# A change to a kernel

A Trainium2 kernel in Tile for eight cores. Each change is traced through the code before it is run; then its result is given, and at the end why.

## The inputs

From the reference program:

~~~python
D_MODEL = 1024
BATCH = 1
SEQ = 512
DEPTH = 1
HEAD_DIM = 64
N_FOX_HEADS = 8
N_DIL_HEADS = 8
FOX_WIDTH = N_FOX_HEADS * HEAD_DIM
DIL_WIDTH = N_DIL_HEADS * HEAD_DIM
MIX_WIDTH = FOX_WIDTH + DIL_WIDTH
IN_WIDTH = 3 * FOX_WIDTH + N_FOX_HEADS + 3 * DIL_WIDTH
DILATION_PATTERNS = ((128, 1), (512, 4), (2048, 16))
Q_BLOCK = 128
RMS_EPS = 1e-6
NEG_INF = -1e30
PEER_HEADS = 8
PEER_NKEYS = 128
PEER_EXPERTS = PEER_NKEYS * PEER_NKEYS
PEER_TOPK = 16
PEER_QDIM = 256
PEER_HALF = PEER_QDIM // 2
PEER_CHUNK = 128
kernel_name = "hybrid_fox_dilated_peer_block"
_drawn_inputs = setup_float32
def setup_float32(seed: int = 0) -> dict:
    key = jax.random.key(0)
    ks = jax.random.split(key, 14)
    f32 = jnp.float32
    sd = D_MODEL ** -0.5
    x = jax.random.normal(ks[0], (BATCH, SEQ, D_MODEL), f32)
    norm1_g = 1.0 + 0.05 * jax.random.normal(ks[1], (DEPTH, D_MODEL), f32)
    w_in = jnp.concatenate([
        sd * jax.random.normal(ks[2], (DEPTH, D_MODEL, 3 * FOX_WIDTH), f32),
        0.1 * sd * jax.random.normal(ks[3], (DEPTH, D_MODEL, N_FOX_HEADS), f32),
        sd * jax.random.normal(ks[4], (DEPTH, D_MODEL, 3 * DIL_WIDTH), f32),
    ], axis=-1)
    b_forget = 3.0 + 0.1 * jax.random.normal(ks[5], (DEPTH, N_FOX_HEADS), f32)
    w_out = MIX_WIDTH ** -0.5 * jax.random.normal(ks[6], (DEPTH, MIX_WIDTH, D_MODEL), f32)
    norm2_g = 1.0 + 0.05 * jax.random.normal(ks[7], (DEPTH, D_MODEL), f32)
    peer_wq = sd * jax.random.normal(ks[8], (DEPTH, D_MODEL, PEER_HEADS * PEER_QDIM), f32)
    peer_subkeys = PEER_HALF ** -0.5 * jax.random.normal(ks[9], (DEPTH, PEER_HEADS, 2, PEER_NKEYS, PEER_HALF), f32)
    peer_u = sd * jax.random.normal(ks[10], (DEPTH, PEER_EXPERTS, D_MODEL), f32)
    peer_v = (PEER_HEADS ** -0.5) * jax.random.normal(ks[11], (DEPTH, PEER_EXPERTS, D_MODEL), f32)
    normf_g = 1.0 + 0.05 * jax.random.normal(ks[12], (D_MODEL,), f32)
    return {"x": x, "norm1_g": norm1_g, "w_in": w_in, "b_forget": b_forget, "w_out": w_out,
            "norm2_g": norm2_g, "peer_wq": peer_wq, "peer_subkeys": peer_subkeys,
            "peer_u": peer_u, "peer_v": peer_v, "normf_g": normf_g}
def setup_float32(seed=0):
    import zlib
    import numpy as np
    out = dict(_drawn_inputs(seed))
    spreads = {}
    factors = {'b_forget': 23.76}
    for name, (base, spread) in spreads.items():
        noise = np.random.default_rng([zlib.crc32(name.encode()), seed]).standard_normal(out[name].shape)
        drawn = base * np.exp(spread * noise) if base else spread * noise
        out[name] = __import__('jax').numpy.asarray(drawn.astype(out[name].dtype))
    for name, factor in factors.items():
        out[name] = (out[name] * factor).astype(out[name].dtype)
    return out
def setup_inputs():
    return {k: jnp.asarray(v).astype(jnp.bfloat16) for k, v in setup_float32(0).items()}
~~~

## The kernel

This version passes the check below.

~~~python
import contextlib
import numpy as np
import ml_dtypes
from concourse import bass, mybir
F32 = mybir.dt.float32
BF = mybir.dt.bfloat16
U32 = mybir.dt.uint32
ALU = mybir.AluOpType
ACTF = mybir.ActivationFunctionType
AX = mybir.AxisListType
GROUPS = [list(range(8))]
ALL = ("core_a", "core_b", "hbm")
EPS = 1e-6
BIG = 1e30
def input_shard_spec():
    return {
        "b_forget": (None, ALL),
        "peer_wq": (None, None, ALL),
        "peer_subkeys": (None, ALL, None, None, None),
        "peer_u": (None, ALL, None),
        "peer_v": (None, ALL, None),
    }
def _dil_tables():
    dist = 384 + np.arange(128)[:, None] - np.arange(512)[None, :]
    mult = ((dist <= 128).astype(np.int32) + (dist % 4 == 0) + (dist % 16 == 0)) * (dist >= 0)
    out = np.empty((8, 128, 512), np.float32)
    for h in range(8):
        bias = np.log(np.maximum(mult, 1)) - 2.0 ** (-(h + 1)) * dist
        out[h] = -np.where(mult > 0, bias, -BIG)
    return out.reshape(8 * 128, 512)
def kernel(tc, ins, outs):
    nc = tc.nc
    out = outs[0]
    bf = ml_dtypes.bfloat16
    eye = np.eye(128, dtype=np.float32)
    seli = (np.arange(128)[:, None] % 16 == np.arange(128)[None, :] % 16)
    iot8 = np.tile(np.repeat(np.arange(128), 8), (128, 1))
    sel32 = (np.arange(128)[:, None] % 32 == np.arange(128)[None, :] % 32)
    cbf = np.concatenate([eye, BIG * np.triu(np.ones((128, 128)), 1), seli, sel32], 1).astype(bf)
    c_iota = nc.inline_tensor(iot8.astype(bf), name="c_iota")
    c_bf = nc.inline_tensor(cbf, name="c_bf")
    cf = np.tile(np.arange(128), (128, 2)).astype(np.uint32).view(np.float32)
    c_f = nc.inline_tensor(cf, name="c_f")
    c_dil = nc.inline_tensor(_dil_tables(), name="c_dil")
    x = ins["x"][0]
    w_in = ins["w_in"][0]
    w_out = ins["w_out"][0]
    u_loc = ins["peer_u"][0]
    v_loc = ins["peer_v"][0]
    wq_loc = ins["peer_wq"][0]
    sk_loc = ins["peer_subkeys"][0, 0]
    sp = nc.sync.partition_id()
    with tc.sbuf_pool(name="const", bufs=1) as cp, tc.sbuf_pool(name="big", bufs=1) as bp, \
            tc.sbuf_pool(name="work", bufs=2) as wp, tc.sbuf_pool(name="ov", bufs=1) as ov, \
            tc.psum_pool(name="pst", bufs=2) as pst, tc.psum_pool(name="psa", bufs=3) as psa, tc.psum_pool(name="psu", bufs=1) as psu, \
            tc.psum_pool(name="psb", bufs=2) as psb:
        nc.scalar.preload_act_table_set("natural_log_exp_and_others")
        xs = [ov.tile([128, 2, 1024], BF, name=f"x_sb{h}", offset=32768 + 4096 * h) for h in range(2)]
        cbf_sb = cp.tile([128, 512], BF, name="cbf_sb")
        def load_x(t):
            nc.sync.dma_start(out=xs[t // 2][:, t % 2, :], in_=x[128 * t:128 * (t + 1), :])
        for t in range(4):
            load_x(t)
        nc.sync.dma_start(out=cbf_sb[:], in_=c_bf[:, :])
        ident, mask_sb = cbf_sb[:, 0:128], cbf_sb[:, 128:256]
        sel_sb = cbf_sb[:, 256:384]
        grows = cp.tile([24, 128], BF, name="grows")
        nc.gpsimd.dma_start(out=grows[0:8, :], in_=ins["norm1_g"][0].rearrange("(o p) -> o p", p=128))
        nc.gpsimd.dma_start(out=grows[8:16, :], in_=ins["norm2_g"][0].rearrange("(o p) -> o p", p=128))
        nc.gpsimd.dma_start(out=grows[16:24, :], in_=ins["normf_g"].rearrange("(o p) -> o p", p=128))
        bfor_b = cp.tile([128, 1], BF, name="bfor_b")
        nc.gpsimd.dma_start(out=bfor_b[:], in_=ins["b_forget"][0:1, :].broadcast_to([128, 1]))
        bfor = cp.tile([128, 1], F32, name="bfor")
        nc.gpsimd.tensor_copy(bfor[:], bfor_b[:])
        sel32 = cp.tile([128, 128], F32, name="sel32")
        nc.gpsimd.tensor_copy(sel32[:], cbf_sb[:, 384:512])
        w_sb = ov.tile([128, 8, 385], BF, name="w_sb", offset=57344)
        def load_w(i, c0, n):
            nc.sync.dma_start(out=w_sb[:, :, i:i + n],
                              in_=w_in[:, bass.ds(sp * n + c0, n)].rearrange("(o p) c -> p o c", p=128))
        load_w(128, 512, 64)
        load_w(192, 2056, 64)
        load_w(384, 1536, 1)
        load_w(0, 0, 64)
        load_w(64, 1544, 64)
        load_w(256, 1024, 64)
        load_w(320, 2568, 64)
        dil_sb = cp.tile([128, 512], F32, name="dil_sb")
        nc.sync.dma_start(out=dil_sb[:], in_=c_dil[bass.ds(sp * 128, 128), :])
        wo_sb = ov.tile([128, 8, 1024], BF, name="wo_sb", offset=98304)
        nc.sync.dma_start(out=wo_sb[0:64], in_=w_out[0:512, :].rearrange("(r p) d -> p r d", p=64))
        nc.sync.dma_start(out=wo_sb[64:128], in_=w_out[512:1024, :].rearrange("(r p) d -> p r d", p=64))
        xos = [bp.tile([32, 1024], BF, name=f"xo_sb{h}") for h in range(2)]
        for t in range(4):
            nc.sync.dma_start(out=xos[t // 2][16 * (t % 2):16 * (t % 2) + 16, :],
                              in_=x[bass.ds(sp * 16 + 128 * t, 16), :])
        u_sb = [ov.tile([128, 4, 1024], BF, name=f"u_sb{b}", offset=8192 * b) for b in range(4)]
        wq_sb = bp.tile([128, 8, 256], BF, name="wq_sb")
        sk_sb = bp.tile([128, 2, 128], BF, name="sk_sb")
        cf_sb = cp.tile([128, 256], F32, name="cf_sb")
        iotau_sb = cf_sb[:].bitcast(U32).rearrange("p (a b) -> p a b", a=2)
        gfb = cp.tile([16, 1024], BF, name="gfb")
        iota_sb = cp.tile([128, 128, 8], BF, name="iota_sb")
        def load_u(lo, hi, hold=None):
            for b in range(lo, hi):
                if hold is not None:
                    nc.gpsimd.tensor_copy(u_sb[b // 2][0:1, 2 * (b % 2), 0:1], hold)
                nc.sync.dma_start(out=u_sb[b // 2][:, 2 * (b % 2):2 * (b % 2) + 2, :],
                                  in_=u_loc[256 * b:256 * (b + 1), :].rearrange("(i p) d -> p i d", p=128))
        epsc = cp.tile([128, 1], F32, name="epsc")
        nc.vector.memset(epsc[:], EPS)
        warm = cp.tile([128, 512], BF, name="warm")
        nc.vector.memset(warm[:], 0.0)
        def warm_up(n):
            wps = psb.tile([128, 512], F32, name="wps", tag="psb")
            for _ in range(n):
                last = nc.tensor.matmul(wps[:], lhsT=warm[:, 0:128], rhs=warm[:], start=True, stop=True)
            return last
        warm_up(9)
        def rms_rstd(dst, ssq, n):
            nc.scalar.activation(dst, ssq, ACTF.Ln, bias=epsc[0:n, :], scale=1.0 / 1024)
            nc.scalar.activation(dst, dst, ACTF.Exp, scale=-0.5)
        def norm1(h):
            xn = ov.tile([128, 2, 1024], BF, name=f"xn{h}", offset=40960 + 4096 * h)
            tps = [(psb if h and d else psa).tile([128, 4, 2, 128], BF, name="tp", tag="psb" if h and d else "psa")
                   for d in range(2)]
            for tl in range(2):
                xt = xs[h][:, tl, :]
                junk = ov.tile([128, 1024], BF, name="junk", offset=65536 + 2048 * (2 * h + tl))
                ss = cp.tile([128, 2], F32, name=f"ss{h}{tl}")
                rstd = cp.tile([128, 1], F32, name=f"rstd{h}{tl}")
                nc.scalar.activation(junk[:, 0:512], xt[:, 0:512], ACTF.Square, accum_out=ss[:, 0:1])
                nc.vector.tensor_tensor_reduce(out=junk[:, 512:1024], in0=xt[:, 512:1024], in1=xt[:, 512:1024],
                                               scale=1.0, scalar=0.0, op0=ALU.mult, op1=ALU.add,
                                               accum_out=ss[:, 1:2])
                nc.vector.tensor_tensor(out=ss[:, 0:1], in0=ss[:, 0:1], in1=ss[:, 1:2], op=ALU.add)
                rms_rstd(rstd[:], ss[:, 0:1], 128)
                nc.vector.tensor_scalar(out=xn[:, tl, :], in0=xt, scalar1=rstd[:], scalar2=None, op0=ALU.mult)
                for d in range(8):
                    nc.tensor.transpose(tps[d // 4][:, d % 4, tl, :], xn[:, tl, 128 * d:128 * d + 128], ident)
            return tps
        def evac_g(dst, ps, d, act):
            if act:
                nc.scalar.activation(dst, ps, ACTF.Copy, scale=gT[:, d:d + 1])
            else:
                nc.vector.tensor_scalar(out=dst, in0=ps, scalar1=gT[:, d:d + 1], scalar2=None, op0=ALU.mult)
        xnTs = [ov.tile([128, 8, 256], BF, name=f"xnT{h}", offset=49152 + 4096 * h) for h in range(2)]
        def evac1(h, tps):
            for d in range(8):
                evac_g(xnTs[h][:, d, :], tps[d // 4][:, d % 4].rearrange("p t c -> p (t c)"), d, d // 4)
        qTs = [bp.tile([128, 256], BF, name=f"qT{h}") for h in range(2)]
        kTs = [bp.tile([128, 256], BF, name=f"kT{h}") for h in range(2)]
        def proj_qk(h, i, dst):
            ps = psb.tile([128, 256], F32, name="ps_qk", tag="psb")
            for d in range(8):
                nc.tensor.matmul(ps[:], lhsT=w_sb[:, d, 128 * i:128 * i + 128], rhs=xnTs[h][:, d, :],
                                 start=(d == 0), stop=(d == 7))
            if i == 0:
                nc.scalar.activation(dst[:], ps[:], ACTF.Copy, scale=-0.125)
            else:
                nc.vector.tensor_copy(dst[:], ps[:])
        cb = cp.tile([128, 512], F32, name="cb")
        def forget(h):
            z_ps = psu.tile([128, 256], F32, name="z_ps", tag="psu")
            for d in range(8):
                nc.tensor.matmul(z_ps[:], lhsT=w_sb[:, d, 384:385].broadcast_to([128, 128]), rhs=xnTs[h][:, d, :],
                                 start=(d == 0), stop=(d == 7))
            az = wp.tile([128, 256], F32, name="az", bufs=1)
            zm = wp.tile([128, 256], F32, name="zm", bufs=1)
            nc.scalar.activation(az[:], z_ps[:], ACTF.Abs, bias=bfor[:])
            nc.vector.tensor_scalar(out=zm[:], in0=z_ps[:], scalar1=bfor[:], scalar2=0.0, op0=ALU.add, op1=ALU.min)
            nc.scalar.activation(az[:], az[:], ACTF.Exp, scale=-1.0)
            nc.scalar.activation(az[:], az[:], ACTF.Ln, bias=1.0)
            nc.vector.tensor_tensor_scan(out=cb[:, 256 * h:256 * h + 256], data0=zm[:], data1=az[:],
                                         initial=cb[:, 255:256] if h else 0.0, op0=ALU.add, op1=ALU.subtract)
        vaug = bp.tile([128, 4, 2, 65], BF, name="vaug")
        nc.gpsimd.memset(vaug[:, :, :, 64:65], 1.0)
        def proj_v(h):
            v_ps = psb.tile([128, 2, 128], F32, name="v_ps", tag="psb")
            for t in range(2):
                for d in range(8):
                    last = nc.tensor.matmul(v_ps[:, t, :], lhsT=xnTs[h][:, d, 128 * t:128 * t + 128],
                                     rhs=w_sb[:, d, 256:384], start=(d == 0), stop=(d == 7))
            nc.vector.tensor_copy(vaug[:, 2 * h:2 * h + 2, :, 0:64], v_ps[:].rearrange("p t (a b) -> p t a b", a=2))
            return last
        def pin(after):
            return tc.issue_after(after.ins) if after is not None else contextlib.nullcontext()
        def scores(qb, hd, after=None):
            W = 128 * (qb + 1)
            pr = slice(64 * hd, 64 * hd + 64)
            s_ps = psa.tile([128, 512], F32, name="s_ps", tag="psa")
            lq = qTs[qb // 2][pr, 128 * (qb % 2):128 * (qb % 2) + 128]
            with pin(after):
                if qb > 1:
                    nc.tensor.matmul(s_ps[:, 0:256], lhsT=lq, rhs=kTs[0][pr, :], start=True, stop=True)
                k0 = 256 * (qb // 2)
                last = nc.tensor.matmul(s_ps[:, k0:W], lhsT=lq, rhs=kTs[qb // 2][pr, 0:W - k0], start=True,
                                        stop=(hd == 1))
                if hd == 0:
                    last = nc.tensor.matmul(s_ps[:, W - 128:W], lhsT=ident, rhs=mask_sb, start=False, stop=True)
            return s_ps, last
        os_ = [bp.tile([128, 2, 128], BF, name=f"o_sb{h}") for h in range(2)]
        def att_p(qb, hd, s_ps, after=None):
            W = 128 * (qb + 1)
            s_sb = wp.tile([128, 512], F32, name="s_sb", bufs=3)
            nm = wp.tile([128, 1], F32, name="nm", bufs=4)
            bias = cb[:, 0:W] if hd == 0 else dil_sb[:, 512 - W:512]
            nc.vector.tensor_tensor_reduce(out=s_sb[:, 0:W], in0=s_ps[:, 0:W], in1=bias, scale=1.0, scalar=3e38,
                                           op0=ALU.add, op1=ALU.min, accum_out=nm[:])
            p_sb = wp.tile([128, 512], BF, name="p_sb", bufs=4)
            with pin(after):
                nc.scalar.activation(p_sb[:, 0:W], s_sb[:, 0:W], ACTF.Exp, bias=nm[:], scale=-1.0)
            return p_sb
        def att_t(qb, p_sb, after=None):
            W = 128 * (qb + 1)
            pt_ps = pst.tile([128, 512], BF, name="pt_ps", tag="pst")
            with pin(after):
                for kb in range(qb + 1):
                    last = nc.tensor.transpose(pt_ps[:, 128 * kb:128 * kb + 128], p_sb[:, 128 * kb:128 * kb + 128],
                                               ident)
            pT = wp.tile([128, 512], BF, name="pT", bufs=3)
            (nc.any if qb < 2 else nc.vector).tensor_copy(pT[:, 0:W], pt_ps[:, 0:W])
            return pT, last
        def att_o(qb, hd, pT, after=None):
            o_ps = psu.tile([128, 65], F32, name="o_ps", tag="psu")
            with pin(after):
                for kb in range(qb + 1):
                    last = nc.tensor.matmul(o_ps[:], lhsT=pT[:, 128 * kb:128 * kb + 128], rhs=vaug[:, kb, hd, :],
                                            start=(kb == 0), stop=(kb == qb))
            rz = wp.tile([128, 1], F32, name="rz", bufs=4)
            nc.vector.reciprocal(rz[:], o_ps[:, 64:65])
            nc.vector.tensor_scalar(out=os_[qb // 2][:, qb % 2, 64 * hd:64 * hd + 64], in0=o_ps[:, 0:64],
                                    scalar1=rz[:], scalar2=None, op0=ALU.mult)
            return last
        mxs = [ov.tile([16, 8, 2, 128], BF, name=f"mx{h}", offset=40960 + 4096 * h) for h in range(2)]
        xgs = [ov.tile([128, 2, 1024], BF, name=f"xg{h}", offset=49152 + 4096 * h) for h in range(2)]
        hs = [bp.tile([128, 256], F32, name=f"h_sb{h}") for h in range(2)]
        xn2s = [bp.tile([32, 1024], BF, name=f"xn2{h}") for h in range(2)]
        def e1(h):
            mx = mxs[h]
            with tc.collective(replica_groups=GROUPS, shared_outs=[mx[:]], sems=1, stream=f"e1{h}") as cc:
                inc = cc.remote_dma_broadcast_einops(mx[:], os_[h][:], remote_sem=cc.sems[0],
                                                     rearrange="R (S p) t h -> S p R t h")
                cc.wait_inc(cc.sems[0], inc, acquire=[mx[:]])
        def mix_t(h, after=None):
            mt_ps = pst.tile([128, 8, 2, 16], BF, name="mt_ps", tag="pst")
            with pin(after):
                for r in range(8):
                    for t in range(2):
                        last = nc.tensor.transpose(mt_ps[:, r, t, :], mxs[h][:, r, t, :], ident[0:16, 0:16])
            mT = bp.tile([128, 8, 32], BF, name=f"mT{h}")
            nc.vector.tensor_copy(mT[:], mt_ps[:].rearrange("p r t q -> p r (t q)"))
            return mT, last
        def out_proj(h, mT, after=None):
            hp = [psb.tile([128, 256], F32, name="h_ps", tag="psb") for n in range(2)]
            with pin(after):
                for c in range(4):
                    nc.tensor.matmul(hp[c // 2][32 * c:32 * c + 32, :], lhsT=ident[0:32, 0:32],
                                     rhs=xos[h][:, 256 * c:256 * c + 256], start=True, stop=False)
                for r in range(8):
                    for c in range(4):
                        lastp = nc.tensor.matmul(hp[c // 2][32 * c:32 * c + 32, :], lhsT=mT[:, r, :],
                                                 rhs=wo_sb[:, r, 256 * c:256 * c + 256], start=False, stop=(r == 7))
            return hp, lastp
        def norm2(h, hp, lastp):
            junk2 = wp.tile([128, 256], BF, name="junk2", bufs=1)
            sq = cp.tile([128, 1], F32, name=f"sq{h}")
            for n in range(2):
                pr = slice(64 * n, 64 * n + 64)
                nc.scalar.activation(junk2[pr, :], hp[n][pr, :], ACTF.Square, accum_out=sq[pr, :])
            sq_ps = pst.tile([128, 1], F32, name="sq_ps", tag="pst")
            with tc.issue_after(lastp.ins):
                lastp = nc.tensor.matmul(sq_ps[:], lhsT=sel32[:], rhs=sq[:], start=True, stop=True)
            rstd2 = cp.tile([128, 1], F32, name=f"rstd2{h}")
            rms_rstd(rstd2[:], sq_ps[:], 128)
            for c in range(4):
                pr = slice(32 * c, 32 * c + 32)
                cs = slice(256 * c, 256 * c + 256)
                if c > 1:
                    aft1 = nc.scalar.activation(xn2s[h][:, cs], hp[1][pr, :], ACTF.Copy, scale=rstd2[pr, :])
                else:
                    aft0 = nc.vector.tensor_scalar(out=xn2s[h][:, cs], in0=hp[0][pr, :], scalar1=rstd2[pr, :],
                                                   scalar2=None, op0=ALU.mult)
            with tc.issue_after(aft0.ins):
                aft0 = nc.vector.tensor_copy(hs[h][0:64, :], hp[0][0:64, :])
            with tc.issue_after(aft1.ins):
                aft1 = nc.scalar.copy(hs[h][64:128, :], hp[1][64:128, :])
            return lastp, aft0, aft1
        def e2(h):
            xg = xgs[h]
            with tc.collective(replica_groups=GROUPS, shared_outs=[xg[:]], sems=1, stream=f"e2{h}") as cc:
                inc = cc.remote_dma_broadcast_einops(xg[:], xn2s[h][:], remote_sem=cc.sems[0],
                                                     repeat="R (t p) d -> S (R p) t d", sizes={"t": 2})
                cc.wait_inc(cc.sems[0], inc, acquire=[xg[:]])
        xTs = [bp.tile([128, 8, 256], BF, name=f"xT{h}") for h in range(2)]
        def tok_t(h, after=None):
            with pin(after):
                for dd in range(2):
                    tp = psa.tile([128, 4, 2, 128], BF, name="tp", tag="psa")
                    for e in range(4):
                        d = 4 * dd + e
                        for t in range(2):
                            last = nc.tensor.transpose(tp[:, e, t, :], xgs[h][:, t, 128 * d:128 * d + 128], ident)
                    for e in range(4):
                        d = 4 * dd + e
                        evac_g(xTs[h][:, d, :], tp[:, e].rearrange("p t c -> p (t c)"), d + 8, dd)
            return last
        uT = ov.tile([128, 16, 8, 128], BF, name="uT", offset=65536)
        def u_block(i, after=None, eva=None):
            pool, tag = (psu, "psu") if i % 3 == 0 else (pst, "pst")
            up = pool.tile([128, 8, 128], BF, name="up", tag=tag)
            with pin(after):
                for d in range(8):
                    last = nc.tensor.transpose(up[:, d, :], u_sb[i // 4][:, i % 4, 128 * d:128 * d + 128], ident)
            act = i in (1, 3, 5, 7, 9, 13)
            with (tc.issue_after(eva[1 + act].ins) if eva else contextlib.nullcontext()):
                (nc.scalar.copy if act else nc.vector.tensor_copy)(uT[:, i, :, :], up[:])
            return last
        tps = norm1(0)
        tps1 = norm1(1)
        gps = pst.tile([128, 24], BF, name="gps", tag="pst")
        nc.tensor.transpose(gps[:], grows[:], ident[0:24, 0:24])
        gT = cp.tile([128, 24], F32, name="gT")
        nc.vector.tensor_copy(gT[:], gps[:])
        evac1(0, tps)
        evac1(1, tps1)
        proj_qk(0, 1, kTs[0])
        forget(0)
        proj_qk(0, 0, qTs[0])
        ua = [(1, 1), (0, 1), (1, 0), (0, 0)]
        sa = [scores(*ua[k])[0] for k in range(2)]
        proj_v(0)
        for k in range(4):
            s_ps = sa[k] if k < 2 else scores(*ua[k])[0]
            p_sb = att_p(*ua[k], s_ps)
            att_o(*ua[k], att_t(ua[k][0], p_sb)[0])
        proj_qk(1, 1, kTs[1])
        proj_qk(1, 0, qTs[1])
        forget(1)
        sA = scores(3, 1)[0]
        sB = scores(2, 1)[0]
        lastv1 = proj_v(1)
        e1(0)
        load_u(0, 3, os_[0][0:1, 0, 0:1])
        nc.sync.dma_start(out=wq_sb[:], in_=wq_loc.rearrange("(o p) c -> p o c", p=128))
        nc.sync.dma_start(out=sk_sb[:], in_=sk_loc.rearrange("h k d -> k h d"))
        nc.sync.dma_start(out=cf_sb[:], in_=c_f[:, :])
        pA = att_p(3, 1, sA)
        pB = att_p(2, 1, sB)
        mT, last = mix_t(0, lastv1)
        sC, last = scores(3, 0, last)
        hp, last = out_proj(0, mT, last)
        pC = att_p(3, 0, sC)
        tA, last = att_t(3, pA, last)
        sD, last = scores(2, 0, last)
        ha = norm2(0, hp, last)
        pD = att_p(2, 0, sD, ha[2])
        tB, last = att_t(2, pB, ha[0])
        last = att_o(3, 1, tA, last)
        tC, last = att_t(3, pC, last)
        last = att_o(2, 1, tB, last)
        tD, last = att_t(2, pD, last)
        last = att_o(3, 0, tC, last)
        last = att_o(2, 0, tD, last)
        e2(0)
        e1(1)
        load_u(3, 6, os_[1][0:1, 0, 0:1])
        skT = bp.tile([128, 2, 128], BF, name="skT")
        skp = pst.tile([128, 2, 128], BF, name="skp", tag="pst")
        for p in range(2):
            nc.tensor.transpose(skp[:, p, :], sk_sb[:, p, :], ident)
        nc.any.tensor_copy(skT[:], skp[:])
        lasta = last
        for i in range(3):
            u_block(i, None, ha)
        v_sb = [ov.tile([128, 4, 1024], BF, name=f"v_sb{b}", offset=8192 * b) for b in range(4)]
        def load_v(b):
            nc.gpsimd.tensor_copy(v_sb[b][0:1, 0, 0:1], xTs[1][0:1, 0, 0:1])
            nc.sync.dma_start(out=v_sb[b][:], in_=v_loc[512 * b:512 * (b + 1), :].rearrange("(i p) d -> p i d", p=128))
        rects = [(0, 1, 16), (1, 1, 8), (2, 2, 5), (4, 4, 3), (8, 8, 1)]
        NC_ = sum(n * b for _, n, b in rects)
        rrs = []
        def route_q(half, after=None):
            q2 = bp.tile([128, 2, 256], BF, name="q2", bufs=2)
            for p in range(2):
                ps = psb.tile([128, 256], F32, name="ps_q2", tag="psb")
                with pin(after):
                    for d in range(8):
                        last = nc.tensor.matmul(ps[:], lhsT=wq_sb[:, d, 128 * p:128 * p + 128],
                                                rhs=xTs[half][:, d, :], start=(d == 0), stop=(d == 7))
                if p == 0:
                    nc.scalar.copy(q2[:, p, :], ps[:])
                else:
                    nc.vector.tensor_copy(q2[:, p, :], ps[:])
            return q2, last
        def route(half, q2):
            vals = bp.tile([128, 2, 2, 16], F32, name="vals", bufs=2)
            for t in range(2):
                s_ps = psb.tile([128, 2, 128], F32, name="sc_ps", tag="psb")
                for p in range(2):
                    nc.tensor.matmul(s_ps[:, p, :], lhsT=q2[:, p, 128 * t:128 * t + 128], rhs=skT[:, p, :],
                                     start=True, stop=True)
                pk = wp.tile([128, 2, 128], F32, name="pk")
                nc.vector.scalar_tensor_tensor(out=pk[:].bitcast(U32), in0=s_ps[:].bitcast(U32), scalar=0xFFFFFF80,
                                               in1=iotau_sb, op0=ALU.bitwise_and, op1=ALU.bitwise_or)
                for p in range(2):
                    nc.vector.max(out=vals[:, t, p, 0:8], in_=pk[:, p, :])
                    pk2 = wp.tile([128, 128], F32, name="pk2")
                    nc.vector.match_replace(out=pk2[:], in_to_replace=vals[:, t, p, 0:8], in_values=pk[:, p, :],
                                            imm_value=-3e38)
                    nc.vector.max(out=vals[:, t, p, 8:16], in_=pk2[:])
            idx = bp.tile([128, 2, 2, 16], U32, name="idx", bufs=2)
            nc.vector.tensor_scalar(out=idx[:], in0=vals[:].bitcast(U32), scalar1=127, scalar2=None,
                                    op0=ALU.bitwise_and)
            nc.vector.tensor_scalar(out=idx[:, :, 0, :], in0=idx[:, :, 0, :], scalar1=7, scalar2=None,
                                    op0=ALU.logical_shift_left)
            dv = bp.tile([128, 2, 2, 16], F32, name="dv", bufs=2)
            nc.vector.tensor_tensor(out=dv[:], in0=vals[:], in1=vals[:, :, :, 0:1].broadcast_to([128, 2, 2, 16]),
                                    op=ALU.subtract)
            nc.vector.tensor_scalar(out=dv[:, :, 0, :], in0=dv[:, :, 0, :], scalar1=-0.015625, scalar2=None,
                                    op0=ALU.add)
            cd = bp.tile([128, 2, NC_], F32, name="cd", bufs=2)
            ci = bp.tile([128, 2, NC_], U32, name="ci", bufs=2)
            o = 0
            for a0, n, b in rects:
                src_a = dv[:, :, 0, a0:a0 + n].unsqueeze(3).broadcast_to([128, 2, n, b])
                src_b = dv[:, :, 1, 0:b].unsqueeze(2).broadcast_to([128, 2, n, b])
                ia = idx[:, :, 0, a0:a0 + n].unsqueeze(3).broadcast_to([128, 2, n, b])
                ib = idx[:, :, 1, 0:b].unsqueeze(2).broadcast_to([128, 2, n, b])
                dsti = slice(o, o + n * b)
                nc.vector.tensor_tensor(out=cd[:, :, dsti].rearrange("p t (a b) -> p t a b", a=n), in0=src_a,
                                        in1=src_b, op=ALU.add)
                nc.vector.tensor_tensor(out=ci[:, :, dsti].rearrange("p t (a b) -> p t a b", a=n), in0=ia,
                                        in1=ib, op=ALU.bitwise_or)
                o += n * b
            nc.vector.scalar_tensor_tensor(out=cd[:].bitcast(U32), in0=cd[:].bitcast(U32), scalar=0xFFFFC000,
                                           in1=ci[:], op0=ALU.bitwise_and, op1=ALU.bitwise_or)
            top = bp.tile([128, 2, 16], F32, name="top", bufs=2)
            for t in range(2):
                nc.vector.max(out=top[:, t, 0:8], in_=cd[:, t, :])
                cd2 = wp.tile([128, NC_], F32, name="cd2")
                nc.vector.match_replace(out=cd2[:], in_to_replace=top[:, t, 0:8], in_values=cd[:, t, :],
                                        imm_value=-3e38)
                nc.vector.max(out=top[:, t, 8:16], in_=cd2[:])
            ge = bp.tile([128, 2, 16], F32, name="ge", bufs=2)
            gz = bp.tile([128, 2], F32, name="gz", bufs=2)
            nc.scalar.activation(ge[:], top[:], ACTF.Exp)
            ids = bp.tile([128, 2, 2, 16], U32, name="ids", bufs=2)
            nc.vector.tensor_scalar(out=ids[:, 0], in0=top[:].bitcast(U32), scalar1=7, scalar2=127,
                                    op0=ALU.logical_shift_right, op1=ALU.bitwise_and)
            nc.vector.tensor_scalar(out=ids[:, 1], in0=top[:].bitcast(U32), scalar1=127, scalar2=None,
                                    op0=ALU.bitwise_and)
            rt = bp.tile([128, 2, 48], BF, name="rt", bufs=2)
            nc.vector.tensor_copy(rt[:, :, 0:32].rearrange("p t (j k) -> p j t k", j=2), ids[:])
            nc.vector.tensor_reduce(out=gz[:], in_=ge[:], axis=AX.X, op=ALU.add)
            nc.vector.reciprocal(gz[:], gz[:])
            nc.vector.tensor_tensor(out=rt[:, :, 32:48], in0=ge[:], in1=gz[:].unsqueeze(2).broadcast_to([128, 2, 16]),
                                    op=ALU.mult)
            rr = bp.tile([16, 8, 2, 48], BF, name="rr", bufs=2)
            with tc.collective(replica_groups=GROUPS, shared_outs=[rr[:]], sems=1, stream=f"e3{half}") as cc:
                inc = cc.remote_dma_broadcast_einops(rr[:], rt[:], remote_sem=cc.sems[0],
                                                     rearrange="R (S q) t f -> S q R t f")
                cc.wait_inc(cc.sems[0], inc, acquire=[rr[:]])
            rrs.append(rr)
        aTs = [ov.tile([128, 16, 256], BF, name=f"aT{h}", offset=32768 + 8192 * h) for h in range(2)]
        def hid(h, i, after=None):
            ps = psa.tile([128, 2, 256], F32, name="hid_ps", tag="psa")
            with pin(after):
                for e in range(2):
                    for d in range(8):
                        last = nc.tensor.matmul(ps[:, e, :], lhsT=uT[:, i + e, d, :], rhs=xTs[h][:, d, :],
                                                start=(d == 0), stop=(d == 7))
            lastg = nc.scalar.activation(aTs[h][:, i:i + 2, :], ps[:], ACTF.Gelu)
            return last, lastg
        grs = []
        def gates(half, after):
            rr = rrs[half]
            ro_ps = pst.tile([128, 3, 2, 16], BF, name="ro_ps", tag="pst")
            rc = bp.tile([16, 2, 3, 8, 16], BF, name="rc", bufs=2)
            with tc.issue_after(after.ins):
                for t in range(2):
                    nc.vector.tensor_copy(rc[:, t].rearrange("q j r k -> q r j k"),
                                          rr[:, :, t, :].rearrange("q r (j k) -> q r j k", j=3))
                    for j in range(3):
                        nc.tensor.transpose(ro_ps[:, j, t, :], rc[:, t, j].rearrange("q r k -> q (r k)"),
                                            ident[0:16, 0:16])
            ro = bp.tile([128, 3, 32], BF, name="ro", bufs=2)
            nc.vector.tensor_copy(ro[:], ro_ps[:].rearrange("p j t q -> p j (t q)"))
            gT_sb = ov.tile([128, 8, 16, 32], BF, name="gT_sb", offset=49152 + 8192 * half)
            for q in range(4):
                oh = wp.tile([128, 2, 128, 8], BF, name="oh", bufs=3)
                def bc(j):
                    return ro[:, j, 8 * q:8 * q + 8].unsqueeze(1).broadcast_to([128, 128, 8])
                nc.vector.tensor_tensor(out=oh[:, 0], in0=iota_sb[:], in1=bc(0), op=ALU.is_equal)
                nc.vector.tensor_tensor(out=oh[:, 1], in0=iota_sb[:], in1=bc(1), op=ALU.is_equal)
                lastv = nc.vector.tensor_tensor(out=oh[:, 1], in0=oh[:, 1], in1=bc(2), op=ALU.mult)
                for g in range(2):
                    g_ps = psb.tile([128, 4, 128], F32, name="g_ps", tag="psb")
                    for tt in range(4):
                        t = 4 * g + tt
                        nc.tensor.matmul(g_ps[:, tt, :], lhsT=oh[:, 1, :, t], rhs=oh[:, 0, :, t],
                                         start=True, stop=True)
                    t0 = 8 * q + 4 * g
                    nc.any.tensor_copy(gT_sb[:, :, :, t0:t0 + 4].rearrange("p s i t -> p t (s i)"), g_ps[:])
            gr = ov.tile([128, 8, 16, 32], BF, name="gr", offset=98304 + 8192 * half)
            with tc.collective(replica_groups=GROUPS, shared_outs=[gr[:]], sems=1, stream=f"e4{half}") as cc:
                inc = cc.remote_dma_broadcast_einops(gr[:], gT_sb[:], remote_sem=cc.sems[0],
                                                     rearrange="R p S i t -> S p R i t")
                cc.wait_inc(cc.sems[0], inc, acquire=[gr[:]])
            grs.append(gr)
            return lastv
        last = tok_t(0, lasta)
        mT, last = mix_t(1, last)
        q2, last = route_q(0, last)
        hp, last = out_proj(1, mT, last)
        hb = norm2(1, hp, last)
        e2(1)
        load_u(6, 8, xn2s[1][0:1, 1023:1024])
        nc.sync.dma_start(out=iota_sb[:], in_=c_iota[:, :].rearrange("p (c t) -> p c t", t=8))
        nc.sync.dma_start(out=gfb[:], in_=ins["normf_g"][:].unsqueeze(0).broadcast_to([16, 1024]))
        route(0, q2)
        last = hb[0]
        for i in range(3, 8):
            last = u_block(i, last, hb)
        for k in range(8):
            h, _ = hid(0, 2 * k, last)
            last = h
            if k == 1:
                last = tok_t(1, last)
            if k == 2:
                q2, last = route_q(1, last)
                route(1, q2)
            if k < 4:
                last = u_block(8 + 2 * k, last)
                last = u_block(9 + 2 * k, last)
            if k == 3:
                for b in range(4):
                    load_v(b)
            if k == 5:
                gates(0, h)
        for k in range(8):
            h, lastg = hid(1, 2 * k, last)
            last = h
            if k == 0:
                lastv = gates(1, h)
        h16 = ov.tile([16, 4, 1024], F32, name="h16", offset=49152)
        for t in range(4):
            for c in range(4):
                p0 = 32 * c + 16 * (t % 2)
                nc.sync.dma_start(out=h16[:, t, 256 * c:256 * c + 256], in_=hs[t // 2][p0:p0 + 16, :])
        with tc.issue_after(lastv.ins):
            for half in range(2):
                for i in range(16):
                    a = aTs[half][:, i, :].rearrange("p (t s q) -> p t s q", t=2, s=8)
                    nc.vector.tensor_tensor(out=a, in0=a,
                                            in1=grs[half][:, :, i, :].rearrange("p s (t q) -> p t s q", t=2),
                                            op=ALU.mult)
        with tc.issue_after(lastg.ins):
            nc.scalar.preload_act_table_set("natural_log_exp_and_others")
        for t in range(4):
            pe_sb = ov.tile([128, 1024], BF, name="pe_sb", offset=65536 + 8192 * t)
            rs = ov.tile([128, 1024], BF, name="rs", offset=67584 + 8192 * t)
            hf = wp.tile([16, 1024], F32, name="hf", bufs=1)
            hg = wp.tile([16, 1024], F32, name="hg", bufs=1)
            cuts = [0, 512, 1024] if t < 3 else [0, 512, 768, 1024]
            nch = len(cuts) - 1
            ssf = wp.tile([16, 3], F32, name="ssf")
            for n in range(nch):
                cs = slice(cuts[n], cuts[n + 1])
                w = cuts[n + 1] - cuts[n]
                ps = psa.tile([128, 512], F32, name="pe_ps", tag="psa")
                for i in range(16):
                    nc.tensor.matmul(ps[:, 0:w], lhsT=aTs[t // 2][:, i, 128 * (t % 2):128 * (t % 2) + 128], rhs=v_sb[i // 4][:, i % 4, cs],
                                     start=(i == 0), stop=(i == 15))
                nc.scalar.copy(pe_sb[:, cuts[n]:cuts[n] + w // 2], ps[:, 0:w // 2])
                nc.vector.tensor_copy(pe_sb[:, cuts[n] + w // 2:cuts[n + 1]], ps[:, w // 2:w])
                with tc.collective(replica_groups=GROUPS, shared_outs=[rs[:, cs]], sems=1, stream=f"e5{t}{n}") as cc:
                    inc = cc.remote_dma_broadcast_einops(rs[:, cs], pe_sb[:, cs], remote_sem=cc.sems[0],
                                                         rearrange="R (S p) d -> S (R p) d")
                    cc.wait_inc(cc.sems[0], inc, acquire=[rs[:, cs]])
                rd = psb.tile([128, 512], F32, name="rd_ps", tag="psb")
                if w == 512:
                    for c in range(4):
                        nc.tensor.matmul(rd[32 * c:32 * c + 32, 0:128], lhsT=sel_sb[:, 0:32],
                                         rhs=rs[:, cuts[n] + 128 * c:cuts[n] + 128 * c + 128], start=True, stop=True)
                    for c in range(4):
                        cc_ = slice(cuts[n] + 128 * c, cuts[n] + 128 * c + 128)
                        nc.vector.tensor_tensor(out=hf[:, cc_], in0=rd[32 * c:32 * c + 16, 0:128], in1=h16[:, t, cc_],
                                                op=ALU.add)
                else:
                    nc.tensor.matmul(rd[:, 0:w], lhsT=sel_sb, rhs=rs[:, cs], start=True, stop=True)
                    nc.vector.tensor_tensor(out=hf[:, cs], in0=rd[0:16, 0:w], in1=h16[:, t, cs], op=ALU.add)
                jf = wp.tile([16, 512], BF, name="jf")
                nc.scalar.activation(jf[:, 0:w], hf[:, cs], ACTF.Square, accum_out=ssf[:, n:n + 1])
                nc.vector.tensor_tensor(out=hg[:, cs], in0=hf[:, cs], in1=gfb[:, cs], op=ALU.mult)
            rf = wp.tile([16, 1], F32, name="rf")
            nc.vector.tensor_reduce(out=rf[:], in_=ssf[:, 0:nch], axis=AX.X, op=ALU.add)
            rms_rstd(rf[:], rf[:], 16)
            of = ov.tile([16, 1024], BF, name="of", offset=69632 + 8192 * t)
            nc.vector.tensor_scalar(out=of[:, 0:512], in0=hg[:, 0:512], scalar1=rf[:], scalar2=None, op0=ALU.mult)
            nc.scalar.activation(of[:, 512:1024], hg[:, 512:1024], ACTF.Copy, scale=rf[:])
            og = ov.tile([128, 1024], BF, name="og", offset=71680 + 8192 * t)
            with tc.collective(replica_groups=GROUPS, shared_outs=[og[:]], sems=1, stream=f"e6{t}") as cc:
                inc = cc.remote_dma_broadcast_einops(og[:], of[:], remote_sem=cc.sems[0],
                                                     repeat="R p d -> S (R p) d")
                cc.wait_inc(cc.sems[0], inc, acquire=[og[:]])
            nc.sync.dma_start(out=out[0, 128 * t:128 * t + 128, :], in_=og[:])
~~~

## The check

Each version is built for the chip and then run in the instruction-level simulator with its race detector on. The run must end, and the outputs must be finite and agree with the reference within bounds. A version can fail by a data race, a semaphore race, a deadlock, NaN or inf, wrong values, a read of memory that it has not written, or a refusal by the build. The simulator fills memory that was never written with NaN and refuses most reads of bytes that still belong to an earlier tile. Tile gives a tile its slot at its first write; tiles of one tag take their slots in the order in which the code first writes them, while other ready work may be reordered; a deadlock over slots is found when the kernel is built. The race detector takes semaphore waits and drains, with what follows from them, as order. Queue order serves between TensorE's matmuls and transposes, except in the row-tile case below; on another engine it does not order a compute instruction's write after an earlier compute instruction's read, whatever the distance. It also counts as data races, when nothing orders them, two engines on one PSUM bank and 32-partition quadrant, reads included; two matmuls from different row tiles of one tiling mode into one bank and quadrant; and two Pool instructions in which different Q7 cores both read or both write the same 16 partitions, the cores being counted from each operand's start partition. A wait on an engine's compute instruction covers its earlier compute instructions. Most reads of SBUF or PSUM bytes last written under another tensor's name are refused, padding included.

## Change 1, to the kernel above

~~~diff
--- before.py
+++ after.py
@@ -161,7 +161,7 @@
                 nc.vector.tensor_copy(dst[:], ps[:])
         cb = cp.tile([128, 512], F32, name="cb")
         def forget(h):
-            z_ps = psu.tile([128, 256], F32, name="z_ps", tag="psu")
+            z_ps = (psb if h else psu).tile([128, 256], F32, name="z_ps", tag="psb" if h else "psu")
             for d in range(8):
                 nc.tensor.matmul(z_ps[:], lhsT=w_sb[:, d, 384:385].broadcast_to([128, 128]), rhs=xnTs[h][:, d, :],
                                  start=(d == 0), stop=(d == 7))
@@ -221,17 +221,17 @@
             pT = wp.tile([128, 512], BF, name="pT", bufs=3)
             (nc.any if qb < 2 else nc.vector).tensor_copy(pT[:, 0:W], pt_ps[:, 0:W])
             return pT, last
-        def att_o(qb, hd, pT, after=None):
-            o_ps = psu.tile([128, 65], F32, name="o_ps", tag="psu")
+        def att_o(qb, hd, pT, o_ps, after=None):
             with pin(after):
                 for kb in range(qb + 1):
-                    last = nc.tensor.matmul(o_ps[:], lhsT=pT[:, 128 * kb:128 * kb + 128], rhs=vaug[:, kb, hd, :],
-                                            start=(kb == 0), stop=(kb == qb))
-            rz = wp.tile([128, 1], F32, name="rz", bufs=4)
-            nc.vector.reciprocal(rz[:], o_ps[:, 64:65])
-            nc.vector.tensor_scalar(out=os_[qb // 2][:, qb % 2, 64 * hd:64 * hd + 64], in0=o_ps[:, 0:64],
-                                    scalar1=rz[:], scalar2=None, op0=ALU.mult)
+                    last = nc.tensor.matmul(o_ps[:, qb % 2, hd, :], lhsT=pT[:, 128 * kb:128 * kb + 128],
+                                            rhs=vaug[:, kb, hd, :], start=(kb == 0), stop=(kb == qb))
             return last
+        def att_z(h, o_ps):
+            rz = wp.tile([128, 2, 2, 1], F32, name="rz", bufs=2)
+            nc.vector.reciprocal(rz[:], o_ps[:, :, :, 64:65])
+            nc.vector.tensor_tensor(out=os_[h][:].rearrange("p t (a b) -> p t a b", a=2), in0=o_ps[:, :, :, 0:64],
+                                    in1=rz[:].broadcast_to([128, 2, 2, 64]), op=ALU.mult)
         mxs = [ov.tile([16, 8, 2, 128], BF, name=f"mx{h}", offset=40960 + 4096 * h) for h in range(2)]
         xgs = [ov.tile([128, 2, 1024], BF, name=f"xg{h}", offset=49152 + 4096 * h) for h in range(2)]
         hs = [bp.tile([128, 256], F32, name=f"h_sb{h}") for h in range(2)]
@@ -262,13 +262,15 @@
                         lastp = nc.tensor.matmul(hp[c // 2][32 * c:32 * c + 32, :], lhsT=mT[:, r, :],
                                                  rhs=wo_sb[:, r, 256 * c:256 * c + 256], start=False, stop=(r == 7))
             return hp, lastp
-        def norm2(h, hp, lastp):
+        def norm2(h, hp, lastp, later=None):
             junk2 = wp.tile([128, 256], BF, name="junk2", bufs=1)
             sq = cp.tile([128, 1], F32, name=f"sq{h}")
             for n in range(2):
                 pr = slice(64 * n, 64 * n + 64)
                 nc.scalar.activation(junk2[pr, :], hp[n][pr, :], ACTF.Square, accum_out=sq[pr, :])
             sq_ps = pst.tile([128, 1], F32, name="sq_ps", tag="pst")
+            if later:
+                lastp = later(lastp)
             with tc.issue_after(lastp.ins):
                 lastp = nc.tensor.matmul(sq_ps[:], lhsT=sel32[:], rhs=sq[:], start=True, stop=True)
             rstd2 = cp.tile([128, 1], F32, name=f"rstd2{h}")
@@ -325,26 +327,29 @@
         evac1(0, tps)
         evac1(1, tps1)
         proj_qk(0, 1, kTs[0])
-        forget(0)
         proj_qk(0, 0, qTs[0])
         ua = [(1, 1), (0, 1), (1, 0), (0, 0)]
         sa = [scores(*ua[k])[0] for k in range(2)]
+        forget(0)
         proj_v(0)
+        o_a = psu.tile([128, 2, 2, 65], F32, name="o_ps", tag="psu")
         for k in range(4):
             s_ps = sa[k] if k < 2 else scores(*ua[k])[0]
             p_sb = att_p(*ua[k], s_ps)
-            att_o(*ua[k], att_t(ua[k][0], p_sb)[0])
+            att_o(*ua[k], att_t(ua[k][0], p_sb)[0], o_a)
+        att_z(0, o_a)
         proj_qk(1, 1, kTs[1])
         proj_qk(1, 0, qTs[1])
-        forget(1)
         sA = scores(3, 1)[0]
         sB = scores(2, 1)[0]
+        forget(1)
         lastv1 = proj_v(1)
         e1(0)
         load_u(0, 3, os_[0][0:1, 0, 0:1])
         nc.sync.dma_start(out=wq_sb[:], in_=wq_loc.rearrange("(o p) c -> p o c", p=128))
         nc.sync.dma_start(out=sk_sb[:], in_=sk_loc.rearrange("h k d -> k h d"))
         nc.sync.dma_start(out=cf_sb[:], in_=c_f[:, :])
+        o_b = psu.tile([128, 2, 2, 65], F32, name="o_ps", tag="psu")
         pA = att_p(3, 1, sA)
         pB = att_p(2, 1, sB)
         mT, last = mix_t(0, lastv1)
@@ -356,12 +361,13 @@
         ha = norm2(0, hp, last)
         pD = att_p(2, 0, sD, ha[2])
         tB, last = att_t(2, pB, ha[0])
-        last = att_o(3, 1, tA, last)
+        last = att_o(3, 1, tA, o_b, last)
         tC, last = att_t(3, pC, last)
-        last = att_o(2, 1, tB, last)
+        last = att_o(2, 1, tB, o_b, last)
         tD, last = att_t(2, pD, last)
-        last = att_o(3, 0, tC, last)
-        last = att_o(2, 0, tD, last)
+        last = att_o(3, 0, tC, o_b, last)
+        last = att_o(2, 0, tD, o_b, last)
+        att_z(1, o_b)
         e2(0)
         e1(1)
         load_u(3, 6, os_[1][0:1, 0, 0:1])
@@ -371,7 +377,7 @@
             nc.tensor.transpose(skp[:, p, :], sk_sb[:, p, :], ident)
         nc.any.tensor_copy(skT[:], skp[:])
         lasta = last
-        for i in range(3):
+        for i in range(6):
             u_block(i, None, ha)
         v_sb = [ov.tile([128, 4, 1024], BF, name=f"v_sb{b}", offset=8192 * b) for b in range(4)]
         def load_v(b):
@@ -380,19 +386,17 @@
         rects = [(0, 1, 16), (1, 1, 8), (2, 2, 5), (4, 4, 3), (8, 8, 1)]
         NC_ = sum(n * b for _, n, b in rects)
         rrs = []
-        def route_q(half, after=None):
-            q2 = bp.tile([128, 2, 256], BF, name="q2", bufs=2)
-            for p in range(2):
-                ps = psb.tile([128, 256], F32, name="ps_q2", tag="psb")
-                with pin(after):
-                    for d in range(8):
-                        last = nc.tensor.matmul(ps[:], lhsT=wq_sb[:, d, 128 * p:128 * p + 128],
-                                                rhs=xTs[half][:, d, :], start=(d == 0), stop=(d == 7))
-                if p == 0:
-                    nc.scalar.copy(q2[:, p, :], ps[:])
-                else:
-                    nc.vector.tensor_copy(q2[:, p, :], ps[:])
-            return q2, last
+        def route_q(half, q2, p, after=None):
+            ps = psb.tile([128, 256], F32, name="ps_q2", tag="psb")
+            with pin(after):
+                for d in range(8):
+                    last = nc.tensor.matmul(ps[:], lhsT=wq_sb[:, d, 128 * p:128 * p + 128], rhs=xTs[half][:, d, :],
+                                            start=(d == 0), stop=(d == 7))
+            if p == 0:
+                nc.scalar.copy(q2[:, p, :], ps[:])
+            else:
+                nc.vector.tensor_copy(q2[:, p, :], ps[:])
+            return last
         def route(half, q2):
             vals = bp.tile([128, 2, 2, 16], F32, name="vals", bufs=2)
             for t in range(2):
@@ -463,14 +467,15 @@
                 cc.wait_inc(cc.sems[0], inc, acquire=[rr[:]])
             rrs.append(rr)
         aTs = [ov.tile([128, 16, 256], BF, name=f"aT{h}", offset=32768 + 8192 * h) for h in range(2)]
-        def hid(h, i, after=None):
+        def hid(h, i, after=None, afterg=None):
             ps = psa.tile([128, 2, 256], F32, name="hid_ps", tag="psa")
             with pin(after):
                 for e in range(2):
                     for d in range(8):
                         last = nc.tensor.matmul(ps[:, e, :], lhsT=uT[:, i + e, d, :], rhs=xTs[h][:, d, :],
                                                 start=(d == 0), stop=(d == 7))
-            lastg = nc.scalar.activation(aTs[h][:, i:i + 2, :], ps[:], ACTF.Gelu)
+            with pin(afterg):
+                lastg = nc.scalar.activation(aTs[h][:, i:i + 2, :], ps[:], ACTF.Gelu)
             return last, lastg
         grs = []
         def gates(half, after):
@@ -511,28 +516,29 @@
             return lastv
         last = tok_t(0, lasta)
         mT, last = mix_t(1, last)
-        q2, last = route_q(0, last)
         hp, last = out_proj(1, mT, last)
-        hb = norm2(1, hp, last)
+        q2a = bp.tile([128, 2, 256], BF, name="q2", bufs=2)
+        hb = norm2(1, hp, last, lambda after: route_q(0, q2a, 0, after))
+        last = route_q(0, q2a, 1, hb[0])
         e2(1)
         load_u(6, 8, xn2s[1][0:1, 1023:1024])
+        nc.gpsimd.tensor_copy(iota_sb[0:1, 0, 0:1], xn2s[1][0:1, 1023:1024])
         nc.sync.dma_start(out=iota_sb[:], in_=c_iota[:, :].rearrange("p (c t) -> p c t", t=8))
         nc.sync.dma_start(out=gfb[:], in_=ins["normf_g"][:].unsqueeze(0).broadcast_to([16, 1024]))
-        route(0, q2)
-        last = hb[0]
-        for i in range(3, 8):
-            last = u_block(i, last, hb)
+        route(0, q2a)
         for k in range(8):
-            h, _ = hid(0, 2 * k, last)
+            h, _ = hid(0, 2 * k, last, hb[2])
             last = h
-            if k == 1:
+            if k == 2:
                 last = tok_t(1, last)
-            if k == 2:
-                q2, last = route_q(1, last)
-                route(1, q2)
-            if k < 4:
-                last = u_block(8 + 2 * k, last)
-                last = u_block(9 + 2 * k, last)
+            if k == 3:
+                q2b = bp.tile([128, 2, 256], BF, name="q2", bufs=2)
+                last = route_q(1, q2b, 0, last)
+                last = route_q(1, q2b, 1, last)
+                route(1, q2b)
+            if k < 5:
+                last = u_block(6 + 2 * k, last, hb)
+                last = u_block(7 + 2 * k, last, hb)
             if k == 3:
                 for b in range(4):
                     load_v(b)
~~~

### Trace

1. The diff, hunk by hunk.
 - `forget`: `z_ps` for h=1 moves from tag "psu" (1 bank) to "psb" (2 banks).
 - `att_o`: four groups now write one `o_ps` tile [128,2,2,65] F32; `att_z` normalises all four at once into `os_[h]`.
 - `norm2`: new `later` callback, called between the Squares and the `sel32` matmul.
 - Main line: `forget(0)` and `forget(1)` move behind scores; `o_a` and `o_b` are added on "psu".
 - `u_block` now runs for i = 0..5 early, and for 6..15 inside the hid loop (k<5).
 - `route_q` is split per p, with `q2` passed in; p=0 of half 0 runs as the callback of `norm2(1, ...)`, p=1 after it.
 - `hid` gains `afterg`; a Pool write to `iota_sb` precedes its DMA; `tok_t(1)` moves to k=2 and `route_q(1)` to k=3.

2. PSUM total. The pools are pst 2, psa 3, psu 1, psb 2, which is 8 banks, all of PSUM. `o_ps` is 2·2·65·4 = 1040 bytes, inside one 2 KiB bank. No pool grows.

3. Do four groups with `start=(kb == 0)` in one bank destroy each other? The Trainium skill on PSUM says that a first matmul clears the written bits over the whole bank but leaves the data. Harm needs a second start while an earlier group still has matmuls to come. For `o_a` the groups are (1,1) with kb 0,1, then (0,1) with kb 0, then (1,0), then (0,0). Both matmuls of a group read the same `pT` and the same `vaug` copy, so they become ready together, and matmuls into one tile's bank keep the order written. For `o_b` the chain of `last` pins (3,1), (2,1), (3,0), (2,0) whole. Each group is complete before the next start; finished columns keep their data.

4. Is `att_z` legal? `reciprocal` reads [128,2,2,1] from PSUM into `rz` in SBUF. The `tensor_tensor` takes `o_ps[:, :, :, 0:64]` from PSUM and `rz` from SBUF, so there is one PSUM tensor input. The output has shape [128,2,2,64] = 256 elements, which matches `os_[h]` viewed with a=2. All four column groups have been written by then.

5. Tag "psu", one slot. First writes come in this order: `z_ps`(0), `o_a`, `o_b`, then `up` for i=0, 3, 6 and so on. `z_ps`(0) is freed by `az` and `zm`, which need only the matmuls and `bfor`. `o_a` is freed by `att_z(0, o_a)`, traced before `o_b`'s first write. `o_b` is freed by `att_z(1, o_b)` before `u_block(0)`. No cycle appears here.

6. Moved `forget` calls. `att_p(0,0)` and `att_p(1,0)` read `cb[:, 0:W]` with W up to 256, after `forget(0)`. `att_p(3, 0, ...)` reads 512 columns after `forget(1)`. `z_ps`(1) on "psb" follows two `ps_qk` tiles, which their own evacuations free, and precedes `v_ps`. The order of writer before reader is kept.

7. Now the callback: which slots are live when `route_q(0, q2a, 0, after)` runs? Just before it stands `hp, last = out_proj(1, mT, last)`, whose line is `hp = [psb.tile([128, 256], F32, name="h_ps", tag="psb") for n in range(2)]`. Both are written by the matmuls, so both "psb" slots belong to `hp[0]` and `hp[1]`.
 Inside `norm2`, the Squares read them. Then `lastp = later(lastp)` traces `ps = psb.tile([128, 256], F32, name="ps_q2", tag="psb")`, with its first write by the d=0 matmul. That is a third tile on a tag with two slots, so it must have the slot of `hp[0]` (or `hp[1]`).

8. When is an `hp` slot freed? Its later readers are, for `hp[0]`, `nc.vector.tensor_scalar(out=xn2s[h][:, cs], in0=hp[0][pr, :], scalar1=rstd2[pr, :], ...)` and `nc.vector.tensor_copy(hs[h][0:64, :], hp[0][0:64, :])`. For `hp[1]` they are `nc.scalar.activation(xn2s..., scale=rstd2[pr, :])` and `nc.scalar.copy(hs[h][64:128, :], ...)`. The normalising reads need `rstd2`, and the `hs` copies are placed behind them by `issue_after(aft0.ins)` and `issue_after(aft1.ins)`. `rstd2` comes from `rms_rstd(rstd2[:], sq_ps[:], 128)`, hence from the `sel32` matmul.

9. What does the `sel32` matmul wait for? `with tc.issue_after(lastp.ins):` now holds the `lastp` that `later` returned, which is the d=7 matmul into `ps_q2`. Both are TensorE instructions, so the edge holds. The chain closes: `ps_q2`'s first matmul waits for an `hp` slot; the slot waits for the `rstd2` readers; they wait for the `sel32` matmul; it is ordered behind the `ps_q2` matmuls. Could the other slot serve? `hp[1]` hangs on the same `rstd2`. Could reordering help? The pinned edge forbids the `sel32` matmul going first. Before the change, the whole of `route_q(0, last)` stood ahead of `out_proj(1, ...)`, so its tiles were freed by their `q2` copies. `norm2(0, ...)` passes no callback and is unaffected.

10. `u_block` coverage. `load_u(0, 3, ...)` brings rows 0..767, which are i=0..5, matching `range(6)`. In the loop k=0 gives 6,7, k=2 gives 10,11, k=4 gives 14,15; `hid(0, 6)` at k=3 reads `uT` 6,7, written at k=0. Every read has an earlier writer.

11. `load_v` at k=3 is traced before `u_block(14)` and `u_block(15)` at k=4, which read `u_sb[3]` at offset 24576, the same bytes as `v_sb[3]`. Whether the new tile waits until `u_sb[3]` is released, or its data is met by a later read, depends on how fixed-offset tiles are given their place; no printed line decides that. At most this would be met in the run, after the build.

12. Remaining places. `hid`'s `afterg` is `hb[2]`, a ScalarE copy, on the same engine as the Gelu. The Pool write into `iota_sb` is one element that the DMA then overwrites under the same name, which is a tracked write after write.

13. Weighing: the cycle of steps 7 to 9 holds on every schedule, and slot deadlocks are found when the kernel is built, ahead of the possible stale read of step 11. The forecast is a deadlock over the two "psb" slots between `h_ps` and `ps_q2` in `norm2(1, ...)`.

Verdict before the run: it deadlocks (chance of passing: 3 in 100).

### Result

The version deadlocked.

~~~text
concourse.bass_interp.DeadlockException: Deadlock detected!
Tile rs_1649 (needed by I-1673, InstRemoteDMABroadcastHostgenTriggerAnt from kernel.py::583) is waiting for a slot of tag 'offset=67584 bytes=2048 bufs=1 align_bytes=32' of pool 'ov' (bufs=1); live tiles on the bytes of that tag's free slots: uT_202.
Tile og_1732 (needed by I-1734, InstRemoteDMABroadcastHostgenTriggerAnt from kernel.py::609) is waiting for a slot of tag 'offset=71680 bytes=2048 bufs=1 align_bytes=32' of pool 'ov' (bufs=1); live tiles on the bytes of that tag's free slots: uT_202.
Tile ps_q2_803 (needed by I-804, InstMatmult from kernel.py::393) is waiting for a slot of tag 'psb' of pool 'psb' (bufs=2); all of that tag's slots are held by h_ps_759, h_ps_760.
If the tiles on a line above must be live at the same time, raise bufs= for their tag or give some of them another tag.
If tiles on the same bytes must be live at the same time, give one of them other bytes, for example with offset= or a larger ring window.
Core 0, ins I-805, InstMatmult from kernel.py::393 deadlocked waiting for instruction I-804, InstMatmult from kernel.py::393 to start in instruction I-805
Core 0, ins I-806, InstMatmult from kernel.py::393 deadlocked waiting for instruction I-805, InstMatmult from kernel.py::393 to start in instruction I-806
Core 0, ins I-812, InstTensorCopy from kernel.py::396 deadlocked waiting for instruction I-811, InstMatmult from kernel.py::393 to complete in instruction I-812
Core 0, ins I-813, InstMatmult from kernel.py::275 deadlocked waiting for instruction I-811, InstMatmult from kernel.py::393 to start in instruction I-813
Core 0, ins I-815, InstActivation from kernel.py::121 deadlocked waiting for instruction I-813, InstMatmult from kernels/t
~~~

## Trying a fix

Step 9 found it: `ps_q2_803` waits for a "psb" slot held by `h_ps_759` and `h_ps_760`, and the `sel32` matmul I-813 waits for I-811. The callback's tile needs a slot outside `hp`; "psa" has three, and both `tp` tiles ahead are evacuated into the `xTs[0]` it reads.

~~~diff
--- before.py
+++ after.py
@@ -388,5 +388,6 @@
         rrs = []
         def route_q(half, q2, p, after=None):
-            ps = psb.tile([128, 256], F32, name="ps_q2", tag="psb")
+            pool, tag = (psb, "psb") if half or p else (psa, "psa")
+            ps = pool.tile([128, 256], F32, name="ps_q2", tag=tag)
             with pin(after):
                 for d in range(8):
~~~

The callback's tile no longer waits for `hp`, so the `sel32` matmul can run and the p=1 tile takes a "psb" slot after the `hs` copies. PSUM stays at eight banks, and the "psa" slot is freed by the scalar copy into `q2a`. The remaining risk is `load_v(3)` traced before `u_block(14)`; its first write should wait for the last use of `u_sb[3]`, which needs nothing from `v_sb[3]`. A pass is likely. Chance of passing: 82 in 100.

The patched version passed the check.

The run confirms that the deadlock is gone and the outputs pass with `load_v` still at k=3; the patched version was not run on a chip. The patch cures the fault for the check. The callback stays ahead of the `sel32` matmul, so no part of the change is given up, but the tile now shares "psa" with `tp` and `hid_ps`. By the code, "psu" would be another place; no printed try tested it.

## Why change 1 failed

The rule comes from the code and the message: a tile that must be written before some tiles of its tag can be released needs a slot that those tiles do not hold, in that tag or in another, because a slot is freed only when all readers of its tile are done. Before the change the whole of `route_q(0, last)` stood ahead of `out_proj(1, ...)`, so the copies into `q2` freed its slots before `hp` took them.

On a chip. The build stops while the instructions are being ordered, so no program exists and nothing reaches a chip.

The trace in hindsight. Steps 7 to 9 decided it, and the message confirms both the holders and the pinned edge.

Step 11 is false in "At most this would be met in the run, after the build". Tile keeps their first writes in program order, each waiting for the last use of the tiles written earlier on its bytes, and the message shows such waits, for `rs` and `og`, in the build. So `v_sb[3]` waits for `u_block(14)` and `u_block(15)`, which need nothing from it, and the patched version keeps that order and passes; the possible stale read that step 13 names does not arise.

Step 3's "matmuls into one tile's bank keep the order written" holds for `o_a` and `o_b`: Tile orders two TensorE accesses to one bank of one tile by queue order, and here that is enough. The chain of `last` pins the groups of `o_b`; those of `o_a` have no such pin and need none, since all their matmuls write one bank of one tile.

The pass also bears out steps 5 and 6, on the "psu" order and the moved `forget` calls.

To carry over. When work is inserted between the write of pool tiles and the computation that their last readers need, count the tag's slots held at that point, and check whether a data dependency or an order edge such as `issue_after` puts that computation behind the inserted tile's first write.
